# A change to a kernel

A Trainium2 kernel in Tile. Each change is traced through the code before it is run; then its result is given, and at the end why.

## The inputs

From the reference program:

~~~python
D_MODEL = 2048
BATCH = 1
SEQ = 512
DEPTH = 1
CHUNK = 64
N_MIXERS = 2
N_RWKV = (DEPTH + N_MIXERS - 1) // N_MIXERS
N_MAMBA = DEPTH // N_MIXERS
RWKV_HEAD = 64
RWKV_HEADS = D_MODEL // RWKV_HEAD
LORA_DECAY = 96
LORA_ICLR = 96
LORA_VALUE = 64
LORA_GATE = 256
GN_EPS = 64e-5
SSM_INNER = 2 * D_MODEL
SSM_HEAD = 64
SSM_HEADS = SSM_INNER // SSM_HEAD
SSM_GROUPS = 8
SSM_HPG = SSM_HEADS // SSM_GROUPS
SSM_STATE = 128
SSM_CONV = 4
SSM_BC = SSM_GROUPS * SSM_STATE
SSM_CONV_DIM = SSM_INNER + 2 * SSM_BC
SSM_PROJ = SSM_INNER + SSM_CONV_DIM + SSM_HEADS
FFN_HIDDEN = 5504
FFN_CONV = 3
RMS_EPS = 1e-6
N_MOD = 6
kernel_name = "rwkv7_mamba2_convffn_sandwich_adaln_trunk"
~~~

The reference program's inputs, by name, type and shape:

~~~text
x: float32 [1, 512, 2048]
c: float32 [1, 2048]
ada_w: float32 [2048, 12288]
ada_b: float32 [12288]
ada_table: float32 [1, 12288]
norm_mix_pre: float32 [1, 2048]
norm_mix_post: float32 [1, 2048]
norm_ffn_pre: float32 [1, 2048]
norm_ffn_post: float32 [1, 2048]
rwkv_mu: float32 [1, 6, 2048]
rwkv_w_rkv: float32 [1, 3, 2048, 2048]
rwkv_w0: float32 [1, 2048]
rwkv_w1: float32 [1, 2048, 96]
rwkv_w2: float32 [1, 96, 2048]
rwkv_a0: float32 [1, 2048]
rwkv_a1: float32 [1, 2048, 96]
rwkv_a2: float32 [1, 96, 2048]
rwkv_v0: float32 [0, 2048]
rwkv_v1: float32 [0, 2048, 64]
rwkv_v2: float32 [0, 64, 2048]
rwkv_g1: float32 [1, 2048, 256]
rwkv_g2: float32 [1, 256, 2048]
rwkv_k_k: float32 [1, 2048]
rwkv_k_a: float32 [1, 2048]
rwkv_r_k: float32 [1, 32, 64]
rwkv_ln_w: float32 [1, 2048]
rwkv_ln_b: float32 [1, 2048]
rwkv_w_o: float32 [1, 2048, 2048]
ssm_w_in: float32 [0, 2048, 10304]
ssm_conv_w: float32 [0, 4, 6144]
ssm_conv_b: float32 [0, 6144]
ssm_dt_bias: float32 [0, 64]
ssm_a_log: float32 [0, 64]
ssm_d: float32 [0, 64]
ssm_norm: float32 [0, 4096]
ssm_w_out: float32 [0, 4096, 2048]
ffn_w_in: float32 [1, 2048, 11008]
ffn_conv_w: float32 [1, 3, 11008]
ffn_conv_b: float32 [1, 11008]
ffn_w_out: float32 [1, 5504, 2048]
~~~

## The kernel

This version passes the check below. Parts that the changes do not touch are left out, as marked.

~~~python
from contextlib import ExitStack, nullcontext
import numpy as np
import concourse.bacc as bacc
import concourse.bass as bass
import concourse.tile as tile
from concourse import mybir
from concourse.bass_utils import run_bass_kernel_spmd
F32 = mybir.dt.float32
F32R = mybir.dt.float32r
AF = mybir.ActivationFunctionType
ALU = mybir.AluOpType
T = 512
P = 128
HD = 64
NC = T // HD
CH = 8
NL, NF = 4, 3
HS = (slice(0, T // 2), slice(T // 2, T))
ALL = slice(0, T)
KAPPA = float(np.exp(-0.5))
RMS_EPS = 1e-6
GN_EPS = 64e-5
VEC_D = ["b0", "b1", "b2", "b3", "b4", "b5", "t0", "t1", "t2", "t3", "t4", "t5", "npre", "npost", "fpre", "fpost",
         "mu0", "mu1", "mu2", "mu3", "mu4", "mu5", "w0", "a0", "kk", "ka", "rk", "lnw", "lnb", "c"]
VI = {n: i for i, n in enumerate(VEC_D)}
class Cfg:
    def __init__(self, D, F, LW, LA, LG):
        self.D, self.F, self.LW, self.LA, self.LG = D, F, LW, LA, LG
        self.KT = D // P
        self.FT = F // P
        self.GT = LG // P
        self.units = plan(self)
        self.nchunks = -(-len(self.units) // CH)
def out_passes(kt):
    sizes = []
    while kt:
        sizes.append(min(kt, 6 if kt > 4 else 4))
        kt -= sizes[-1]
    return sizes
def plan(g):
    KT, FT, GT = g.KT, g.FT, g.GT
    u = []
    nv0 = min(3, KT - 2) if KT > 2 else 0
    for kt in range(KT):
        u += [("w1", kt, 0), ("a1", kt, 0)] + [("g1", kt, j) for j in range(GT)]
        u += [("v", kt, b) for b in range(nv0)]
    for b in range(nv0, KT - 2):
        u += [("v", kt, b) for kt in range(KT)]
    u += [("v", kt, b) for kt in range(KT) for b in (KT - 2, KT - 1)]
    for b in range(KT - 2):
        u += [("k", kt, b) for kt in range(KT // 2)] + [("w2", 0, b), ("a2", 0, b)]
        u += [("k", kt, b) for kt in range(KT // 2, KT)]
    u += [(n, 0, KT - 2) for n in ("w2", "a2")]
    u += [("k", kt, b) for kt in range(KT) for b in (KT - 2, KT - 1)]
    u += [(n, 0, KT - 1) for n in ("w2", "a2")]
    for b in range(KT):
        u += [("r", kt, b) for kt in range(KT)]
        if b:
            u += [("g2", j, b - 1) for j in range(GT)]
    u += [("g2", j, KT - 1) for j in range(GT)]
    w0 = min(6, KT // 2)
    u += [("wo", kt, b) for b in (0, 1) for kt in range(w0)]
    u += [("wo", kt, b) for kt in range(w0, KT) for b in (0, 1)]
    for b in range(2, KT - NL):
        u += [("wo", kt, b) for kt in range(KT)]
    for _ in range(2):
        u += [("wo", kt, b) for b in range(KT - NL, KT) for kt in range(KT)]
    for _ in range(2):
        u += [("fi", kt, q * FT + j) for kt in range(KT) for j in range(NF) for q in (0, 1)]
    for j in range(NF, FT):
        u += [("fi", kt, q * FT + j) for q in (0, 1) for kt in range(KT)]
    b0 = 0
    for n in out_passes(KT):
        for _ in range(1 if b0 + n < KT else 2):
            u += [("fo", f, b) for f in range(FT) for b in range(b0, b0 + n)]
        b0 += n
    return u
def consts():
    i = np.arange(P)
    col = {}
    parts = []
    def add(name, a):
        col[name] = (sum(p.shape[1] for p in parts), a.shape[1])
        parts.append(a.astype(np.float32))
    h, m = i // HD, i % HD
    j = np.arange(HD)
    add("id64", (m[:, None] == j[None]).astype(np.float32))
    add("bo", (h[:, None] == h[None]).astype(np.float32))
    add("bo64", (h[:, None] == h[None]) / 64.0)
    add("cen", np.eye(P) - (h[:, None] == h[None]) / 64.0)
    strict = (j[None] < m[:, None]).astype(np.float32)
    add("m1", np.concatenate([strict, np.ones((P, HD)), strict], 1))
    incl = (m[:, None] <= j[None]).astype(np.float32)
    one = np.ones((P, HD), np.float32)
    hA = (h == 0)[:, None]
    add("m2", np.concatenate([np.where(hA, one, incl), np.where(hA, incl, one)], 1))
    add("mq0", np.concatenate([np.where(hA, one, incl), one], 1))
    add("mq1", np.concatenate([one, np.where(hA, incl, one)], 1))
    sc = np.ones((P, T), np.float32)
    sc[:, ::HD] = 0
    add("scan", sc)
    add("sel", (i % 32 == 0).astype(np.float32)[:, None])
    return np.concatenate(parts, 1), col
CONST, CCOL = consts()
def body(ctx, tc, g, ap):
    nc = tc.nc
    KT, FT, GT, D = g.KT, g.FT, g.GT, g.D
    V, S, G, PE = nc.vector, nc.scalar, nc.gpsimd, nc.tensor
    PSUM, DRAM = bass.MemoryType.PSUM, bass.MemoryType.DRAM
    cp = ctx.enter_context(tc.tile_pool(name="cp", bufs=1))
    wp = ctx.enter_context(tc.tile_pool(name="wp", bufs=1))
    pp = ctx.enter_context(tc.tile_pool(name="pp", bufs=1, space=PSUM))
    dp = ctx.enter_context(tc.tile_pool(name="dp", bufs=1, space=DRAM))
    def bank(i, shape=(P, T)):
        return pp.tile(list(shape), F32, tag=f"b{i}", name=f"bk{i}")
    def dram(name, shape):
        return dp.tile(list(shape), F32, tag=name, name=name)
    vec = cp.tile([P, len(VEC_D), KT], F32, name="vec")
    S.dma_start(vec, ap["vec"])
    fvec = cp.tile([P, 4, 2 * FT], F32, name="fvec")
    S.dma_start(fvec, ap["fvec"])
    ones = cp.tile([P, P], F32, name="ones")
    V.memset(ones, 1.0)
    def vc(name, kt):
        return vec[:, VI[name], kt:kt + 1]
    eps_r = cp.tile([P, 1], F32, name="eps_r")
    V.memset(eps_r, RMS_EPS)
    eps_g = cp.tile([P, 1], F32, name="eps_g")
    V.memset(eps_g, GN_EPS)
    bt = cp.tile([P, 6, KT], F32, name="bt")
    V.tensor_tensor(bt, vec[:, 0:6, :], vec[:, 6:12, :], ALU.add)
    oka = cp.tile([P, KT], F32, name="oka")
    V.tensor_scalar(oka, vec[:, VI["ka"], :], -1.0, 1.0, ALU.mult, ALU.add)
    csig = cp.tile([P, KT], F32, name="csig")
    S.activation(csig, vec[:, VI["c"], :], AF.Sigmoid)
    cs = cp.tile([P, KT], F32, name="cs")
    V.tensor_tensor(cs, csig, vec[:, VI["c"], :], ALU.mult)
    shm = cp.tile([P, KT], F32, name="shm")
    sm = cp.tile([P, KT], F32, name="sm")
    mods = {q: cp.tile([P, KT], F32, name=f"mod{q}") for q in (2, 3, 4, 5)}
    wst = {"load": 0, "split": 0, "use": 0, "raw": {}, "half": {}}
    def w_load():
        c = wst["load"]
        if c >= g.nchunks:
            return
        r = wp.tile([P, CH * P], F32, tag="wr", name="wr", bufs=3)
        nc.sync.dma_start(r, ap["w"][c])
        wst["raw"][c] = r
        wst["load"] = c + 1
    def w_split():
# ... lines 151 to 156 left out
        hi = wp.tile([P, n], F32R, tag="wh", name="wh", bufs=4)
        lo = wp.tile([P, n], F32R, tag="wl", name="wl", bufs=4)
# ... lines 159 to 162 left out
    def unit(*key):
        i = wst["use"]
        assert g.units[i] == key, (i, g.units[i], key)
        h = i // (CH // 2)
        while wst["load"] < min(g.nchunks, h // 2 + 3):
            w_load()
        while wst["split"] <= min(2 * g.nchunks - 1, h + 2):
            w_split()
        hi, lo = wst["half"][h]
        o = (i % (CH // 2)) * P
        wst["use"] = i + 1
        return hi[:, o:o + P], lo[:, o:o + P]
    sides, fast = [], []
    nt = [0]
    def tick():
        nt[0] += 1
        for s in list(sides):
            for _ in range(2 if s in fast and nt[0] % 2 else 1):
                if next(s, "end") == "end":
                    sides.remove(s)
                    break
    def drain(*gens):
        while any(s in sides for s in gens):
            tick()
    def mm3(out, key, x, start, stop, m=P, kp=P, cs=ALL):
        wh, wl = unit(*key)
        xh, xl = x
        PE.matmul(out[:, cs], wh[0:kp, 0:m], xh[0:kp, cs], start=start, stop=False)
        PE.matmul(out[:, cs], wh[0:kp, 0:m], xl[0:kp, cs], start=False, stop=False)
        PE.matmul(out[:, cs], wl[0:kp, 0:m], xh[0:kp, cs], start=False, stop=stop)
        tick()
    def split(pool, src, tag, bufs, parts=P, tagl=None):
        hi = pool.tile([P, T], F32R, tag=tag + "h", name=tag + "h", bufs=bufs)
        lo = pool.tile([P, T], F32R, tag=tag + "l", name=tag + "l", bufs=bufs)
        S.copy(hi[0:parts], src)
        V.tensor_tensor(lo[0:parts], src, hi[0:parts].bitcast(F32), ALU.subtract)
        return hi, lo
    def rstd(pool, acc, b, name):
        ps = bank(b)
        PE.matmul(ps, ones, acc, start=True, stop=True)
        return rstd_of(pool, ps, name)
    def rstd_of(pool, ps, name):
        r = pool.tile([P, T], F32, tag=name, name=name)
        S.activation(r, ps, AF.Ln, bias=eps_r, scale=1.0 / D)
        S.activation(r, r, AF.Exp, scale=-0.5)
        return r
    def exps(after, *acts):
        with tc.issue_after(after.ins):
            last = S.preload_act_table_set("natural_log_exp_and_others")
        for a in acts:
            with tc.issue_after(last.ins):
                last = S.activation(*a[0], **a[1])
        return last
    XB = KT + 1
    xp = ctx.enter_context(tc.tile_pool(name="xp", bufs=1))
    early = ExitStack()
    kp_ = early.enter_context(tc.tile_pool(name="kcp", bufs=1))
    cst = kp_.tile([P, CONST.shape[1]], F32, name="cst")
    S.dma_start(cst, ap["cst"])
    def K(name):
        o, n = CCOL[name]
        return cst[:, o:o + n]
    lp = early.enter_context(tc.tile_pool(name="lp", bufs=1))
# ... lines 226 to 231 left out
    d_y = [dram(f"d_y{i}", (P, T)) for i in range(KT)]
    d_x1 = [dram(f"d_x1{i}", (P, T)) for i in range(KT)]
    hp_stack = ExitStack()
    hp = hp_stack.enter_context(tc.tile_pool(name="hp", bufs=1))
    h_t = [hp.tile([P, T + 1], F32, tag=f"h{k}", name=f"h{k}") for k in range(KT)]
    s1 = ExitStack()
    sp = s1.enter_context(tc.tile_pool(name="sp", bufs=1))
    crep = sp.tile([P, KT, 32], F32, name="crep")
    V.tensor_copy(crep, cs.unsqueeze(2).to_broadcast([P, KT, 32]))
    ada_q = {}
    def ada_load(kt):
        if kt < KT:
            hs = []
            hk = -(-KT // 2)
            for q in range(0, KT, hk):
                t = sp.tile([P, hk, 2 * P], F32, tag="ada", name="ada", bufs=3)
                n = min(hk, KT - q)
                nc.sync.dma_start(t[:, 0:n], ap["ada1"][kt, :, q:q + n])
                hs += [t[:, i] for i in range(n)]
            ada_q[kt] = hs
    acc = sp.tile([P, T], F32, name="acc")
    for kt in range(KT):
# ... lines 254 to 256 left out
    for kt in range(KT):
# ... lines 258 to 260 left out
        else:
            sq = sp.tile([P, T], F32, tag="xn", name="sq", bufs=3)
# ... lines 263 to 265 left out
    def gemv(kt):
        if kt >= KT:
            return
        ps = bank(7)
        rows = ada_q.pop(kt)
        for q in range(KT):
            j = q % 4
            PE.matmul(ps[32 * j:32 * j + 32, 0:2 * P], crep[:, q], rows[q], start=q < 4, stop=q >= KT - 4)
        ev = sp.tile([P, 2 * P], F32, tag="ev", name="ev", bufs=2)
        n = min(4, KT) * 32
        S.copy(ev[0:n], ps[0:n, 0:2 * P])
        ada_q[("ev", kt)] = (ev, n)
    def gsel(kt):
        if kt >= KT:
            return
        ev, n = ada_q.pop(("ev", kt))
        ps = bank(7)
        for q in range(2):
            PE.matmul(ps[:, q:q + 1], ev[0:n, q * P:(q + 1) * P], K("sel")[0:n], start=True, stop=True)
        V.tensor_tensor(shm[:, kt:kt + 1], ps[:, 0:1], bt[:, 0, kt:kt + 1], ALU.add)
        V.tensor_tensor(sm[:, kt:kt + 1], ps[:, 1:2], bt[:, 1, kt:kt + 1], ALU.add)
        V.tensor_scalar(sm[:, kt:kt + 1], sm[:, kt:kt + 1], 1.0, vc("npre", kt), ALU.add, ALU.mult)
    def hslot():
        return (xp.tile([P, T], F32R, tag="xh", name="xh", bufs=XB), xp.tile([P, T], F32R, tag="xl", name="xl", bufs=XB))
    def split_to(hl, src):
        S.copy(hl[0], src)
        V.tensor_tensor(hl[1], src, hl[0].bitcast(F32), ALU.subtract)
        return hl
# ... lines 294 to 298 left out
    def pre(kt):
        if kt >= KT:
            return
        h = h_t[kt]
        xn = sp.tile([P, T], F32, tag="xn", name="xn", bufs=3)
        G.tensor_tensor(xn, h[:, 1:T + 1], rs1, ALU.mult)
        V.memset(h[:, 0:1], 0.0)
        S.activation(h[:, 1:T + 1], xn, AF.Identity, bias=shm[:, kt:kt + 1], scale=sm[:, kt:kt + 1])
        xxs[kt] = sp.tile([P, T], F32, tag="xx", name="xx", bufs=2)
        G.tensor_tensor(xxs[kt], h[:, 0:T], h[:, 1:T + 1], ALU.subtract)
# ... lines 309 to 313 left out
    for kt in range(KT):
# ... lines 315 to 317 left out
        def mixed(m):
            t = sp.tile([P, T], F32, tag="xm", name="xm", bufs=4)
            V.scalar_tensor_tensor(t, xx, vc(f"mu{m}", kt), h[:, 1:T + 1], ALU.mult, ALU.add)
            return t
# ... lines 322 to 334 left out
    for src, n, fn, dst in [(lbank[0], g.LW, AF.Tanh, d_th), (lbank[1], g.LA, AF.Copy, d_al)] + [
            (lbank[2 + j], P, AF.Sigmoid, d_sg[j]) for j in range(GT)]:
        t = sp.tile([P, T], F32, tag="xm", name="lr", bufs=4)
# ... lines 338 to 340 left out
    def ada_jobs(pool, vis, bk, pace, KS=2, bufs=2, eng=None, extra=0):
        eng = eng or V
        QC = min(512, D)
        nb = QC // P
        todo = [(vi, q, k0) for vi in vis for q in range(D // QC) for k0 in range(0, KT, KS)]
        got = {}
        done = []
        def fetch(i):
            if i < len(todo):
                vi, q, k0 = todo[i]
                got[i] = pool.tile([P, KS, QC], F32, tag="js", name="js", bufs=bufs)
                (G if eng is G else nc.sync).dma_start(got[i], ap["ada2"][vi - 2, q, :, k0:k0 + KS])
        def finish():
            vi, q, a = done.pop()
            ps = bank(bk)
            for b in range(nb):
                PE.matmul(ps[:, b:b + 1], a[:, b * P:(b + 1) * P], ones[:, 0:1], start=True, stop=True)
                yield
            V.tensor_tensor(mods[vi][:, q * nb:(q + 1) * nb], ps[:, 0:nb], bt[:, vi, q * nb:(q + 1) * nb], ALU.add)
        for i in range(bufs):
            fetch(i)
        yield
        t = 0
        for n, (vi, q, k0) in enumerate(todo):
            if k0 == 0:
                a = pool.tile([P, QC], F32, tag="ja", name="ja", bufs=1)
            w = got.pop(n)
            for i in range(KS):
                k = k0 + i
                if k == 0:
                    eng.tensor_scalar(a, w[:, i], cs[:, k:k + 1], None, ALU.mult)
                elif eng is G:
                    G.tensor_scalar(w[:, i], w[:, i], cs[:, k:k + 1], None, ALU.mult)
                    G.tensor_tensor(a, a, w[:, i], ALU.add)
                else:
                    eng.scalar_tensor_tensor(a, w[:, i], cs[:, k:k + 1], a, ALU.mult, ALU.add)
                if i == KS - 1:
                    fetch(n + bufs)
                if k0 >= KT // 2 and done:
                    yield from finish()
                t += 1
                yield
                if t % pace[0] < pace[1]:
                    yield
                for _ in range(extra):
                    yield
            if k0 + KS >= KT:
                done.append((vi, q, a))
        for _ in range(6):
            yield
        yield from finish()
    vp_stack = ExitStack()
    vp = vp_stack.enter_context(tc.tile_pool(name="vp", bufs=1))
    def v_out(ps, b):
        vs = vp.tile([P, T], F32, tag="vs", name="vs", bufs=2)
        S.copy(vs, ps)
        G.dma_start(d_v[b], vs)
        yield
        tp = bank(2 + b % 2)
        for q in range(T // P):
            PE.matmul(tp[:, q * P:(q + 1) * P], vs[:, q * P:(q + 1) * P], K("cen"), start=True, stop=True)
        vt = vp.tile([P, T // P, P], F32, tag="vt", name="vt", bufs=2)
        V.tensor_copy(vt, tp.rearrange("p (q c) -> p q c", c=P))
        G.dma_start(d_vt[b].rearrange("(q p) c -> p q c", p=P), vt)
        yield
    def x_rest():
        for kt in range(KT):
            h = h_t[kt]
            xx = vp.tile([P, T], F32, tag="xx", name="xx", bufs=2)
            V.tensor_tensor(xx, h[:, 0:T], h[:, 1:T + 1], ALU.subtract)
            for m, d in ((1, d_xk), (0, d_xr)):
                t = vp.tile([P, T], F32, tag=f"xm{m}", name="xm", bufs=2)
                V.scalar_tensor_tensor(t, xx, vc(f"mu{m}", kt), h[:, 1:T + 1], ALU.mult, ALU.add)
                G.dma_start(d[kt], t)
                yield
    xrest = x_rest()
    sides.append(xrest)
    jobs = ada_jobs(vp, (4,), 7, (4, 1), 1)
# ... lines 419 to 421 left out
    sides += vouts
    def kinner(name, b, x, ps, cs=ALL):
        for kt in range(KT):
            mm3(ps, (name, kt, b), x[kt], kt == 0, kt == KT - 1, cs=cs)
        return ps
    for b in range(nv0, KT - 2):
        ps = kinner("v", b, xv, bank(b % 2))
# ... lines 429 to 435 left out
    def next_x(dst, x, kt):
        t = lp.tile([P, T], F32, tag="rl", name="rl", bufs=3)
        nc.sync.dma_start(t, dst[kt])
        x[kt] = split_to(hslot(), t)
    def kouter(name, blocks, banks, x, after=None):
        ps = [bank(b) for b in banks]
        for kt in range(KT):
            for i, b in enumerate(blocks):
                mm3(ps[i], (name, kt, b), x[kt], kt == 0, kt == KT - 1)
            if after:
                after(kt)
        return ps
# ... lines 448 to 453 left out
        for _ in o:
# ... lines 455 to 458 left out
    lop = early.enter_context(tc.tile_pool(name="lop", bufs=1))
    ip = early.enter_context(tc.tile_pool(name="ip", bufs=1))
    sc = early.enter_context(tc.tile_pool(name="sc", bufs=1))
    ss_stack = ExitStack()
    pool_of = [ss_stack.enter_context(tc.tile_pool(name="scn1", bufs=1))]
    def c2(tag, bufs=1, shape=(P, NC, HD)):
        return pool_of[0].tile(list(shape), F32, tag=tag, name=tag, bufs=bufs)
    BND = [c2(f"bnd{i}", 1, (P, NC, 3, HD)) for i in range(2)]
    AB = c2("Ab", 1, (P, NC, P))
# ... lines 468 to 470 left out
    def lasting(tag, shape):
        return sc.tile(list(shape), F32, tag=tag, name=tag)
    TT, BH = lasting("tt", (P, NC, P)), lasting("bh", (P, NC, P))
    RI = lasting("ri", (P, 2, NC, HD))
    LH = [lasting(f"lh{i}", (P, NC, P)) for i in range(2)]
    RH = [lasting(f"rh{i}", (P, 2, NC, HD)) for i in range(2)]
    def fixed_parts():
        V.memset(TT, 0.0)
        yield
        V.memset(BH, 0.0)
        for i, hv in enumerate(HV):
            idb = K("id64")[hv].unsqueeze(1).to_broadcast([HD, NC, HD])
            yield
            V.tensor_copy(LH[i][hv, :, i * HD:i * HD + HD], idb)
            yield
            V.tensor_copy(RH[i][hv, 1 - i], idb)
            yield
            V.tensor_copy(RI[hv, 1 - i], idb)
    fixed = fixed_parts()
    lor = {}
    def lora_load(name, d, n):
        t = lp.tile([P, T], F32, tag="rl", name="rl", bufs=3)
        nc.sync.dma_start(t[0:n], d[0:n])
        lor[name] = split(lop, t[0:n], "lo" + name[-1], 1, n)
    lora_load("w0", d_th, g.LW)
    lora_load("w1", d_al, g.LA)
    d_bnd = [dram(f"d_bnd{i}", (P, NC, 3, HD)) for i in range(KT)]
# ... lines 498 to 500 left out
    BP = 4 if KT % 4 == 0 else 2
    NB = KT // BP
    BLK = BP * 32
    d_tn = [dram(f"d_tn{i}", (BP, 2, 2, NC, 32, 32)) for i in range(NB)]
    d_tt = [dram(f"d_tt{i}", (BP, 2, 2, NC, 32, 32)) for i in range(NB)]
    HV = (slice(0, HD), slice(HD, P))
    def flat(t):
        return t.rearrange("p c i -> p (c i)")
    prior = []
    def stage1(p, kps, zps):
        kf = kps
        sw = c2("sw")
# ... lines 513 to 517 left out
        sq = c2("sq")
# ... lines 519 to 525 left out
        E = c2("v", 2, (P, NC, HD + 1))
        V.memset(E[:, :, 0:1], 1.0)
        yield
        Ei = c2("Ei")
# ... lines 530 to 532 left out
        rs = c2("sq")
        V.tensor_scalar(flat(rs), ssp, 1e-24, None, ALU.max)
        yield
        with tc.issue_after(ei.ins):
            S.activation(rs, rs, AF.Ln)
            prior[:] = [S.activation(rs, rs, AF.Exp, scale=-0.5)]
        kp = c2("kp")
        V.tensor_tensor(flat(kp), flat(f), kf, ALU.mult)
        G.dma_start(d_kp[p], kp)
        G.dma_start(d_e[p], E[:, :, 1:HD + 1])
        bnd = BND[p % 2]
        yield
        kk = c2("kkn")
        V.scalar_tensor_tensor(flat(kk), kf, vc("kk", p), flat(rs), ALU.mult, ALU.mult)
        for i, hv in enumerate(HV):
            V.tensor_tensor(bnd[hv, :, 2 - 2 * i], kp[hv], Ei[hv], ALU.mult)
        yield
        for i, hv in enumerate(HV):
            V.scalar_tensor_tensor(AB[hv, :, HD - i * HD:P - i * HD], kk[hv], -1.0, E[hv, :, 0:HD], ALU.mult, ALU.mult)
        b = c2("cs")
        V.tensor_tensor(flat(b), flat(kk), flat(a), ALU.mult)
        for i, hv in enumerate(HV):
            V.tensor_tensor(bnd[hv, :, 2 * i], b[hv], Ei[hv], ALU.mult)
        G.dma_start(d_bnd[p], bnd)
# ... lines 557 to 566 left out
    def inverse(n):
        A = ip.tile([P, 32, 32], F32, tag="ia", name="ia")
        X = ip.tile([P, 32, 32], F32, tag="ix", name="ix")
        t = ip.tile([P, 32 * 8 + 16], F32, tag="it", name="it")
        for _ in range(8):
# ... lines 572 to 583 left out
        for _ in range(8):
# ... lines 585 to 596 left out
        yield
    def load_a(p):
        n, q = p // BP, p % BP
        rhs = c2("rhs", 1, (P, NC, P))
        ab = c2("sw", 1, (P, NC, 32))
        for i, hv in enumerate(HV):
            nc.sync.dma_start(rhs[hv], d_gs[p][hv, :, HD * i:HD * i + P])
            o = 2 * HD * (1 - i)
            nc.sync.dma_start(ab[i * HD + 32:i * HD + 64], d_gs[p][i * HD + 32:i * HD + 64, :, o:o + 32])
        tn = c2("tn", 1, (P, NC, 32))
        for h in range(2):
            nc.sync.dma_start(tn[h * HD:h * HD + 32], d_tn[n][q, h, 0].rearrange("c i j -> i c j"))
            for d in range(2):
                o = h * HD + d * 32
                nc.sync.dma_start(TT[o:o + 32, :, o:o + 32], d_tt[n][q, h, d].rearrange("c i j -> i c j"))
        return rhs, ab, tn
    def load_b(p):
        for i, hv in enumerate(HV):
            nc.sync.dma_start(BH[hv, :, HD - i * HD:P - i * HD], d_bnd[p][hv, :, 2 * i])
        E = c2("Ei")
        nc.sync.dma_start(E, d_e[p])
        kp = c2("kp")
        nc.sync.dma_start(kp, d_kp[p])
        return E, kp
    def load_v(p, h):
        t = svs[h] = c2(f"sv{h}", 1, (P, NC // 2, 2, HD))
        vt = d_vt[p][h * T // 2:(h + 1) * T // 2].rearrange("(c t) (h i) -> h t c i", t=HD, i=HD)
        nc.sync.dma_start(t[HD:P, :, 0], vt[0])
        nc.sync.dma_start(t[0:HD, :, 1], vt[1])
        if h == 0:
            V.memset(t[0:HD, 0, 0], 0.0)
            V.memset(t[HD:P, 0, 1], 0.0)
    def solve(p):
        rhs, ab, tn = ld_a.pop(p)
        up = bank(3, (P, NC, 32))
        us = c2("us", 1, (P, NC, 32))
        for c in range(NC):
            for h in range(2):
                lo = slice(h * HD + 32, h * HD + 64)
                PE.matmul(up[h * HD:h * HD + 32, c], ab[lo, c], TT[lo, c, lo], start=True, stop=True)
        S.copy(us[0:32], up[0:32])
        S.copy(us[64:96], up[64:96])
        yield
        yield
        wz = bank(3, (P, NC, 32))
        for c in range(NC):
            for h in range(2):
                hi = slice(h * HD, h * HD + 32)
                PE.matmul(wz[hi, c], tn[hi, c], us[hi, c], start=True, stop=True)
        V.tensor_copy(TT[0:32, :, 32:64], wz[0:32])
        V.tensor_copy(TT[64:96, :, 96:128], wz[64:96])
        yield
        yield
        for c0 in (0, 4):
            hb = bank(4 if c0 else 3, (P, 4, P))
            for c in range(c0, c0 + 4):
                PE.matmul(hb[:, c - c0], TT[:, c], rhs[:, c], start=True, stop=True)
            cp_ = V.tensor_copy if c0 else S.copy
            cp_(LH[0][HV[1], c0:c0 + 4], hb[HV[1]])
            cp_(LH[1][HV[0], c0:c0 + 4], hb[HV[0]])
            yield
            yield
        if p + 1 < KT:
            ld_a[p + 1] = load_a(p + 1)
    def transfer():
        for p in range(KT):
            while not queue:
                yield
            while p >= 2 and p - 2 not in bonused:
                yield
            rsb = queue.pop(0)
            E, kp = ld_b.pop(p)
            v = c2("v")
            nc.sync.dma_start(v, d_v[p])
            el = c2("el", 2, (P, NC))
            V.tensor_copy(el, E[:, :, HD - 1])
            for i, hv in enumerate(HV):
                V.tensor_tensor(RI[hv, i], rsb[hv], E[hv], ALU.mult)
                S.copy(RH[i][hv, i], RI[hv, i])
            yield
            rkr = c2("sq")
            V.scalar_tensor_tensor(flat(rkr), flat(rsb), vc("rk", p), flat(kp), ALU.mult, ALU.mult)
            taken.add(p)
            yield
            for c0 in (0, 4):
                gb = bank(5 if c0 else 3, (P, 4, 2, HD))
                for c in range(c0, c0 + 4):
                    PE.matmul(gb[:, c - c0], BH[:, c], RI[:, :, c], start=True, stop=True)
                for i in range(2):
                    o = HV[1 - i]
                    V.tensor_tensor(RH[i][o, :, c0:c0 + 4].rearrange("p q c i -> p c q i"), gb[o],
                                    K("m2")[o].rearrange("p (q i) -> p q i", i=HD).unsqueeze(1).to_broadcast([HD, 4, 2, HD]), ALU.mult)
                yield
                yield
            grammed.add(p)
            bb = bank(2)
            PE.matmul(bb, K("bo"), flat(rkr), start=True, stop=True)
            bv = c2("bv", 2)
            V.tensor_tensor(flat(bv), bb, flat(v), ALU.mult)
            yield
            qzs = [None, None]
            for h in range(2):
                while at[0] < 8 * (p - 1) + 4 + 4 * h:
                    yield
                qzs[h] = [c2(f"qz{i}{h}", 1, (P, 2, NC // 2, HD)) for i in range(2)]
                for i in range(2):
                    qb = bank(4 + i, (P, 4, 2, HD))
                    for c in range(4):
                        PE.matmul(qb[:, c], LH[i][:, 4 * h + c], RH[i][:, :, 4 * h + c], start=True, stop=True)
                    V.tensor_tensor(qzs[h][i].rearrange("p q c i -> p c q i"), qb,
                                    K(f"mq{i}").rearrange("p (q i) -> p q i", i=HD).unsqueeze(1).to_broadcast([P, 4, 2, HD]), ALU.mult)
                    yield
                ready[(p, h)] = (qzs[h], el, bv)
            if p + 1 < KT:
                for i, hv in enumerate(HV):
                    nc.sync.dma_start(LH[i][hv, :, HD - i * HD:P - i * HD], d_bnd[p + 1][hv, :, 2 - 2 * i])
                ld_b[p + 1] = load_b(p + 1)
                yield from solve(p + 1)
    def chain():
        for p in range(KT):
            yp = bank((7, 1)[p % 2])
            for c in range(NC):
                while (p, c // 4) not in ready:
                    yield
                qz, el, bv = ready[(p, c // 4)]
                sv, q = svs[c // 4][:, c % 4], c % 4
                if c < NC - 1:
                    sb = bank(6, (P, HD))
                    for i, hv in enumerate(HV):
                        PE.matmul(sb[hv], qz[i][:, 1 - i, q], sv[:, i], start=True, stop=True)
                    sn = svs[(c + 1) // 4][:, (c + 1) % 4]
                    for i, hv in enumerate(HV):
                        if c % 2:
                            V.tensor_scalar(sn[hv, i], sb[hv], el[hv, c:c + 1], None, ALU.mult)
                        else:
                            S.activation(sn[hv, i], sb[hv], AF.Copy, scale=el[hv, c:c + 1])
                for i, hv in enumerate(HV):
                    PE.matmul(yp[hv, c * HD:(c + 1) * HD], sv[:, i], qz[i][:, i, q], start=True, stop=True)
                at[0] += 1
                if c % 4 == 3 and p + 1 < KT:
                    load_v(p + 1, c // 4)
                yield
                yield
            tail = norm(p, yp, bv)
            next(tail)
            sides.append(tail)
    def norm(p, yp, bv):
        sqy = c2("sqy")
        sqi = S.activation(flat(sqy), yp, AF.Square)
        yield
        vb = bank(2)
        PE.matmul(vb, K("bo64"), flat(sqy), start=True, stop=True)
        rs = c2("sqy")
        exps(sqi, ((flat(rs), vb, AF.Ln), dict(bias=eps_g)), ((rs, rs, AF.Exp), dict(scale=-0.5)))
        yield
        cen = rs
        V.scalar_tensor_tensor(flat(cen), yp, vc("lnw", p), flat(rs), ALU.mult, ALU.mult)
        V.scalar_tensor_tensor(flat(cen), flat(bv), vc("lnb", p), flat(cen), ALU.add, ALU.add)
        bonused.add(p)
        while p not in zgs:
            yield
        y = c2("y")
# ... lines 759 to 761 left out
    def lora2(p):
        zw, za = bank(2), bank(3)
        mm3(zw, ("w2", 0, p), lor["w0"], True, True, kp=g.LW)
        mm3(za, ("a2", 0, p), lor["w1"], True, True, kp=g.LA)
        return zw, za
    sides.append(fixed)
    inv = [inverse(n) for n in range(NB)]
    begun = set()
    def invert_ready(done):
        for n in range(NB):
            if n not in begun and done >= (n + 1) * BP:
                begun.add(n)
                sides.append(inv[n])
    s1_of = None
    kb = (0, 1, 7)
    for b in range(KT - 2):
        ps = bank(kb[b % 3])
        for kt in range(KT):
# ... lines 780 to 796 left out
    def last_two():
        yield from s1_of
        yield from stage1(KT - 1, pk[1], z)
    s1_last = last_two()
# ... lines 801 to 805 left out
    yx = [None] * KT
    def gate(p):
        while len(normed) < p - 1:
            tick()
        zg = bank(2)
        for j in range(GT):
            mm3(zg, ("g2", j, p), lor["g" + str(j)], j == 0, j == GT - 1)
        zgs[p] = c2("zg", 2)
        S.copy(flat(zgs[p]), zg)
    ld_a, ld_b = {}, {}
    queue, normed, bonused, taken, grammed = [], set(), set(), set(), set()
    svs, at, ready = [None, None], [0], {}
    s2_a, s2_b = transfer(), chain()
    for b in range(KT):
        ps = bank(0 if b else kb[KT % 3])
        for kt in range(KT):
            mm3(ps, ("r", kt, b), xr[kt], kt == 0, kt == KT - 1)
            if b == KT - 1 and kt < KT - 3:
                next_x(d_y, yx, kt)
        if b:
            gate(b - 1)
        else:
            drain(s1_last)
            invert_ready(KT)
            drain(fixed)
            ss_stack.close()
            pool_of[0] = ss_stack.enter_context(tc.tile_pool(name="scn2", bufs=1))
            jp = pool_of[0]
            drain(inv[0])
            ld_a[0], ld_b[0] = load_a(0), load_b(0)
            for i, hv in enumerate(HV):
                nc.sync.dma_start(LH[i][hv, :, HD - i * HD:P - i * HD], d_bnd[0][hv, :, 2 - 2 * i])
            for _ in solve(0):
                pass
            load_v(0, 0)
            load_v(0, 1)
            sides.extend((s2_a, s2_b))
            jobs = ada_jobs(jp, (2,), 2, (1, 1), 1, 2, G, 2)
            sides.append(jobs)
        drain(inv[min(b + 1, KT - 1) // BP])
        while len(taken) < b - 1:
            tick()
        rsb = sc.tile([P, NC, HD], F32, tag="rsb", name="rsb", bufs=2)
        S.copy(flat(rsb), ps)
        queue.append(rsb)
    gate(KT - 1)
    po = [bank(0), None]
    w0 = min(6, KT // 2)
    for kt in range(w0):
        if yx[kt] is None:
            next_x(d_y, yx, kt)
        mm3(po[0], ("wo", kt, 0), yx[kt], kt == 0, False)
    while len(grammed) < KT:
        tick()
    po[1] = bank(3)
    for kt in range(w0):
        mm3(po[1], ("wo", kt, 1), yx[kt], kt == 0, False)
    for kt in range(w0, KT):
        if kt + 2 < KT and yx[kt + 2] is None and kt + 3 < KT:
            next_x(d_y, yx, kt + 2)
        if kt == KT - 2:
            next_x(d_y, yx, kt)
        if kt == KT - 1:
            drain(s2_a, s2_b)
            while len(normed) < KT:
                tick()
            next_x(d_y, yx, kt)
        for i in range(2):
            mm3(po[i], ("wo", kt, i), yx[kt], kt == 0, kt == KT - 1)
    drain(jobs)
    ss_stack.close()
    early.close()
    ap_ = ctx.enter_context(tc.tile_pool(name="actp", bufs=1))
    def spare(i, name):
        return ap_.tile([P, T], F32, tag=f"act{FT - 1 - i}", name=name)
    gm, sf, gf = (cp.tile([P, KT], F32, name=n) for n in ("gm", "sf", "gf"))
# ... lines 882 to 885 left out
    xts, sqs, hts, hus = ([spare(KT + o + i, n) for i in range(m)] for o, m, n in (
        (4, 6, "xt"), (10, 2, "osq"), (12, 2, "ht"), (14, 2, "hu")))
    def block_out(b, ps, acc, dst, sq, cs=ALL):
        S.copy(dst[:, cs], ps[:, cs])
        if b == 0:
            S.activation(acc[:, cs], ps[:, cs], AF.Square)
        else:
            S.activation(sq[:, cs], ps[:, cs], AF.Square)
            V.tensor_tensor(acc[:, cs], acc[:, cs], sq[:, cs], ALU.add)
    def rstd_to(r, acc, b, cs):
        ps = bank(b)
        PE.matmul(ps[:, cs], ones, acc[:, cs], start=True, stop=True)
        S.activation(r[:, cs], ps[:, cs], AF.Ln, bias=eps_r, scale=1.0 / D)
        S.activation(r[:, cs], r[:, cs], AF.Exp, scale=-0.5)
# ... lines 900 to 902 left out
        cs = HS[h]
        for kt in range(min(4, KT)):
# ... lines 905 to 907 left out
        for kt in range(KT):
# ... lines 909 to 923 left out
        for kt in range(KT):
# ... lines 925 to 937 left out
                G.dma_start(d_x1[kt], yo[kt])
                yield
    for b in range(KT - NL):
        ps = po[b] if b < 2 else kinner("wo", b, yx, bank(2 + b % 2))
        yo[b] = spare(b, "yo")
        block_out(b, ps, acc1, yo[b], sqs[b % 2])
        if b == 1:
            jobs = ada_jobs(ap_, (3,), 7, (1, 1), 1, 3)
            sides.append(jobs)
    for b in range(KT - NL, KT):
        yo[b] = spare(b, "yo")
    halves = [between(0), between(1)]
# ... lines 950 to 962 left out
    def conv(ps, c, tag):
        u = ap_.tile([P, T], F32, tag=tag, name=tag, bufs=2)
        S.activation(u, ps, AF.Identity, bias=fvec[:, 3, c:c + 1], scale=fvec[:, 2, c:c + 1])
        V.scalar_tensor_tensor(u[:, 1:T], ps[:, 0:T - 1], fvec[:, 1, c:c + 1], u[:, 1:T], ALU.mult, ALU.add)
        V.scalar_tensor_tensor(u[:, 2:T], ps[:, 0:T - 2], fvec[:, 0, c:c + 1], u[:, 2:T], ALU.mult, ALU.add)
        return u
    def hidden(j, pg, pv):
        ug = conv(pg, j, "ug")
        S.activation(ug, ug, AF.Silu)
        uv = conv(pv, FT + j, "uv")
        act[j] = ap_.tile([P, T], F32, tag=f"act{j}", name="act")
        V.tensor_tensor(act[j], ug, uv, ALU.mult)
    order = (2, 3, 6, 4, 5, 0, 1)
    pf = [bank(order[i]) for i in range(2 * NF)]
    for h in range(2):
        for kt in range(KT):
# ... lines 979 to 984 left out
    jobs = ada_jobs(ap_, (5,), 7, (8, 7), 1, 3)
# ... lines 986 to 997 left out
    acc2 = ap_.tile([P, T], F32, name="acc2")
    rs4 = ap_.tile([P, T], F32, name="rs4")
    fo = [None] * KT
    def last(h, b):
        cs = HS[h]
        rstd_to(rs4, acc2, b, cs)
        yield
        for kt in range(KT):
            if h:
                xt = ap_.tile([P, T], F32, tag=f"act{kt % FT}", name="x1t")
            else:
                xt = ap_.tile([P, T], F32, tag="uv", name="x1t", bufs=2)
            nc.sync.dma_start(xt[:, cs], d_x1[kt][:, cs])
            e = G if h and kt % 4 == 3 else V
            if e is V:
                V.scalar_tensor_tensor(fo[kt][:, cs], fo[kt][:, cs], gf[:, kt:kt + 1], rs4[:, cs], ALU.mult, ALU.mult)
            else:
                S.activation(fo[kt][:, cs], fo[kt][:, cs], AF.Copy, scale=gf[:, kt:kt + 1])
                G.tensor_tensor(fo[kt][:, cs], fo[kt][:, cs], rs4[:, cs], ALU.mult)
            e.tensor_tensor(xt[:, cs], fo[kt][:, cs], xt[:, cs], ALU.add)
            nc.sync.dma_start(ap["out"][kt, :, cs], xt[:, cs])
            yield
    b0 = 0
    nb = 0
    for n in out_passes(KT):
        end = b0 + n == KT
        for h in range(2 if end else 1):
            cs = HS[h] if end else ALL
            pf = [bank((nb + i) % 8) for i in range(n)]
            nb += n
            ahl = {}
            for f in range(FT):
                for e in range(f, min(f + 3, FT)):
                    if e not in ahl:
                        ahl[e] = hslot()
                        S.copy(ahl[e][0][:, cs], act[e][:, cs])
                        V.tensor_tensor(ahl[e][1][:, cs], act[e][:, cs], ahl[e][0][:, cs].bitcast(F32), ALU.subtract)
                for i in range(n):
                    mm3(pf[i], ("fo", f, b0 + i), ahl[f], f == 0, f == FT - 1, cs=cs)
                del ahl[f]
            for i in range(n):
                b = b0 + i
                if h == 0:
                    fo[b] = xp.tile([P, T], F32, tag="xh" if b % 2 else "xl", name="fo", bufs=XB)
                sq = ap_.tile([P, T], F32, tag="ug", name="osq", bufs=2)
                block_out(b, pf[i], acc2, fo[b], sq, cs)
            if end:
                tail = last(h, (nb + 4) % 8)
                if h:
                    for _ in tail:
                        pass
                else:
                    sides.append(tail)
        b0 += n
    while sides:
        tick()
WMAP = [("w1", "rwkv_w1"), ("a1", "rwkv_a1"), ("g1", "rwkv_g1"), ("w2", "rwkv_w2"), ("a2", "rwkv_a2"), ("g2", "rwkv_g2"),
        ("wo", "rwkv_w_o"), ("fi", "ffn_w_in"), ("fo", "ffn_w_out")]
def layout(x):
    D, F = x["x"].shape[-1], x["ffn_w_out"].shape[1]
    g = Cfg(D, F, x["rwkv_w1"].shape[2], x["rwkv_a1"].shape[2], x["rwkv_g1"].shape[2])
    KT, FT = g.KT, g.FT
# ... lines 1060 to 1082 left out
def kernel(**inputs):
    g, arrays = layout({n: np.asarray(v) for n, v in inputs.items()})
    nc = bacc.Bacc("TRN2", target_bir_lowering=False, num_devices=1)
    ap = {n: nc.dram_tensor(n, v.shape, mybir.dt.from_np(v.dtype), kind="ExternalInput").ap() for n, v in arrays.items()}
    ap["out"] = nc.dram_tensor("out", (g.KT, P, T), F32, kind="ExternalOutput").ap()
    with tile.TileContext(nc, schedule_with_timeline_sim=True) as tc:
        with ExitStack() as ctx:
            body(ctx, tc, g, ap)
    r = run_bass_kernel_spmd(nc, [arrays], core_ids=[0])
    out = r.results[0]["out"]
    return np.ascontiguousarray(out.reshape(g.D, T).T)[None]
~~~

## The check

Each version is built for the chip and then run in the instruction-level simulator with its race detector on. The run must end, and the outputs must be finite and agree with the reference within bounds. A version can fail by a data race, a semaphore race, a deadlock, NaN or inf, wrong values, a read of memory that it has not written, or a refusal by the build. The simulator fills memory that was never written with NaN and refuses most reads of bytes that still belong to an earlier tile. Tile gives a tile its slot at its first write; tiles of one tag take their slots in the order in which the code first writes them, while other ready work may be reordered; a deadlock over slots is found when the kernel is built.

## Change 1, to the kernel above

~~~diff
--- before.py
+++ after.py
@@ -15,6 +15,7 @@
 NC = T // HD
 CH = 8
 NL, NF = 4, 3
+BW, W0, N2 = 4, 2, 1
 HS = (slice(0, T // 2), slice(T // 2, T))
 ALL = slice(0, T)
 KAPPA = float(np.exp(-0.5))
@@ -37,6 +38,8 @@
         sizes.append(min(kt, 6 if kt > 4 else 4))
         kt -= sizes[-1]
     return sizes
+def first_out(kt):
+    return max(1, kt - W0), 2 + N2
 def plan(g):
     KT, FT, GT = g.KT, g.FT, g.GT
     u = []
@@ -57,11 +60,11 @@
         u += [("r", kt, b) for kt in range(KT)]
         if b:
             u += [("g2", j, b - 1) for j in range(GT)]
-    u += [("g2", j, KT - 1) for j in range(GT)]
-    w0 = min(6, KT // 2)
-    u += [("wo", kt, b) for b in (0, 1) for kt in range(w0)]
-    u += [("wo", kt, b) for kt in range(w0, KT) for b in (0, 1)]
-    for b in range(2, KT - NL):
+    w0, n0 = first_out(KT)
+    u += [("wo", kt, 0) for kt in range(w0)] + [("g2", j, KT - 1) for j in range(GT)]
+    u += [("wo", kt, b) for b in range(1, n0) for kt in range(w0)]
+    u += [("wo", kt, b) for kt in range(w0, KT) for b in range(n0)]
+    for b in range(n0, KT - NL):
         u += [("wo", kt, b) for kt in range(KT)]
     for _ in range(2):
         u += [("wo", kt, b) for b in range(KT - NL, KT) for kt in range(KT)]
@@ -714,7 +717,7 @@
                 yield from solve(p + 1)
     def chain():
         for p in range(KT):
-            yp = bank((7, 1)[p % 2])
+            yp = bank((1, 7)[p % 2])
             for c in range(NC):
                 while (p, c // 4) not in ready:
                     yield
@@ -816,63 +819,69 @@
     queue, normed, bonused, taken, grammed = [], set(), set(), set(), set()
     svs, at, ready = [None, None], [0], {}
     s2_a, s2_b = transfer(), chain()
+    opened, jobs = [], []
+    def begin():
+        while s1_last in sides:
+            yield
+        invert_ready(KT)
+        while fixed in sides or inv[0] in sides:
+            yield
+        ss_stack.close()
+        pool_of[0] = ss_stack.enter_context(tc.tile_pool(name="scn2", bufs=1))
+        opened.append(True)
+        ld_a[0], ld_b[0] = load_a(0), load_b(0)
+        for i, hv in enumerate(HV):
+            nc.sync.dma_start(LH[i][hv, :, HD - i * HD:P - i * HD], d_bnd[0][hv, :, 2 - 2 * i])
+        for _ in range(BW):
+            yield
+        yield from solve(0)
+        load_v(0, 0)
+        load_v(0, 1)
+        jobs.append(ada_jobs(pool_of[0], (2,), 2, (1, 1), 1, 2, G, 2))
+        sides.extend((s2_a, s2_b, jobs[0]))
     for b in range(KT):
-        ps = bank(0 if b else kb[KT % 3])
+        ps = bank((kb[KT % 3], kb[(KT - 2) % 3])[b] if b < 2 else 0)
         for kt in range(KT):
             mm3(ps, ("r", kt, b), xr[kt], kt == 0, kt == KT - 1)
             if b == KT - 1 and kt < KT - 3:
                 next_x(d_y, yx, kt)
-        if b:
+        if b == 0:
+            sides.append(begin())
+        else:
+            while not opened:
+                tick()
             gate(b - 1)
-        else:
-            drain(s1_last)
-            invert_ready(KT)
-            drain(fixed)
-            ss_stack.close()
-            pool_of[0] = ss_stack.enter_context(tc.tile_pool(name="scn2", bufs=1))
-            jp = pool_of[0]
-            drain(inv[0])
-            ld_a[0], ld_b[0] = load_a(0), load_b(0)
-            for i, hv in enumerate(HV):
-                nc.sync.dma_start(LH[i][hv, :, HD - i * HD:P - i * HD], d_bnd[0][hv, :, 2 - 2 * i])
-            for _ in solve(0):
-                pass
-            load_v(0, 0)
-            load_v(0, 1)
-            sides.extend((s2_a, s2_b))
-            jobs = ada_jobs(jp, (2,), 2, (1, 1), 1, 2, G, 2)
-            sides.append(jobs)
         drain(inv[min(b + 1, KT - 1) // BP])
         while len(taken) < b - 1:
             tick()
         rsb = sc.tile([P, NC, HD], F32, tag="rsb", name="rsb", bufs=2)
         S.copy(flat(rsb), ps)
         queue.append(rsb)
-    gate(KT - 1)
-    po = [bank(0), None]
-    w0 = min(6, KT // 2)
-    for kt in range(w0):
-        if yx[kt] is None:
-            next_x(d_y, yx, kt)
-        mm3(po[0], ("wo", kt, 0), yx[kt], kt == 0, False)
-    while len(grammed) < KT:
-        tick()
-    po[1] = bank(3)
-    for kt in range(w0):
-        mm3(po[1], ("wo", kt, 1), yx[kt], kt == 0, False)
+    w0, n0 = first_out(KT)
+    po = [None] * n0
+    for b in range(n0):
+        if b == 1:
+            while len(grammed) < KT:
+                tick()
+            gate(KT - 1)
+        if b == 2:
+            while (KT - 1, 1) not in ready:
+                tick()
+        po[b] = bank((0, 3, 5, 4)[b])
+        for kt in range(w0):
+            if yx[kt] is None:
+                while kt not in normed:
+                    tick()
+                next_x(d_y, yx, kt)
+            mm3(po[b], ("wo", kt, b), yx[kt], kt == 0, False)
     for kt in range(w0, KT):
-        if kt + 2 < KT and yx[kt + 2] is None and kt + 3 < KT:
-            next_x(d_y, yx, kt + 2)
-        if kt == KT - 2:
-            next_x(d_y, yx, kt)
-        if kt == KT - 1:
-            drain(s2_a, s2_b)
-            while len(normed) < KT:
-                tick()
-            next_x(d_y, yx, kt)
-        for i in range(2):
-            mm3(po[i], ("wo", kt, i), yx[kt], kt == 0, kt == KT - 1)
-    drain(jobs)
+        while kt not in normed:
+            tick()
+        next_x(d_y, yx, kt)
+        for b in range(n0):
+            mm3(po[b], ("wo", kt, b), yx[kt], False, kt == KT - 1)
+    drain(s2_a, s2_b)
+    drain(jobs[0])
     ss_stack.close()
     early.close()
     ap_ = ctx.enter_context(tc.tile_pool(name="actp", bufs=1))
@@ -938,7 +947,7 @@
                 G.dma_start(d_x1[kt], yo[kt])
                 yield
     for b in range(KT - NL):
-        ps = po[b] if b < 2 else kinner("wo", b, yx, bank(2 + b % 2))
+        ps = po[b] if b < n0 else kinner("wo", b, yx, bank((2, 6)[b % 2]))
         yo[b] = spare(b, "yo")
         block_out(b, ps, acc1, yo[b], sqs[b % 2])
         if b == 1:
~~~

### Trace

1. The diff in order.
 - Constants `BW, W0, N2 = 4, 2, 1`, and `first_out(16)` = (14, 3).
 - `plan`: wo block 0 for kt 0..13 comes before the last g2 pair. Blocks 1 and 2 for kt 0..13 follow, then kt 14, 15 over three blocks, then blocks 3..11.
 - `chain`: `yp` banks change from (7, 1) to (1, 7).
 - The setup after r block 0 becomes a side generator `begin` (pool scn1 to scn2, loads, `solve(0)`, jobs).
 - r block banks: 1, 7, then 0. The waits `drain(s1_last)`, `drain(fixed)` and `drain(inv[0])` go, and `while not opened` arrives.
 - wo start: `po` has three banks (0, 3, 5), with waits on `normed`, `grammed` and `ready`.
 - Later wo blocks use banks 2 and 6, with `b < n0`.

2. Unit order. The code uses ("wo", 0..13, 0), then `gate(15)` uses ("g2", 0..1, 15), then blocks 1 and 2 for kt 0..13, then kt 14 and 15 with b = 0, 1, 2. `kinner` follows for b = 3..11. The plan lists exactly this. No side generator in the printed lines calls `unit`. The assert in `unit` holds.

3. Start flags. In the last part `mm3(po[b], ..., False, kt == KT - 1)` passes start False, and each `po[b]` was opened with `kt == 0` at kt 0. Each of banks 0, 3 and 5 holds one group. No other group is opened in them, as step 5 shows.

4. Banks around `begin`. r block 0 is in kb[1] = 1, block 1 in kb[2] = 7, later blocks in 0. Does `yp(0)` in bank 1 meet block 0? `rsb(0)` is copied right after `drain(inv[0])`, while the chain starts at least 12 ticks after the opening, so the copy comes first. Does `yp(1)` in bank 7 meet block 1? It is written only after `ready[(1, 0)]`, which needs `rsb(1)` in `queue`, so that copy is also first. Block 2 in bank 0 starts after `opened`, so after `s1_last`. Whether `stage1(14)` has finished with its bank before r block 1 lies partly in left-out lines.

5. Banks of `po`. Bank 0 has no user in `transfer`, `chain`, `norm` or `solve`. Bank 3 is last used by the gram of p = 15, and `len(grammed) < KT` waits for it. Bank 5 is last used by qz of (15, 1), and `(KT - 1, 1) not in ready` waits for that. `gate(15)` now comes after 14 norms. `norm(15)` alone waits for `zgs[15]`, and block 0 needs only norms 0..13, so there is no circular wait.

6. The pool switch inside a side. `begin` waits for `s1_last`, `fixed` and `inv[0]` before `ss_stack.close()`. `inverse` tiles come from `ip`, and `gate(0)` takes "zg" only after `opened`. This closes.

7. Reads of `d_y`. In the wo part each `next_x` stands behind `while kt not in normed`. One reader is unchanged: `if b == KT - 1 and kt < KT - 3: next_x(d_y, yx, kt)`, for kt 0..12 inside r block 15. It has no wait of its own. Has `norm(12)` been issued by then? It depends on how many ticks the sides have had, and `begin` moved their start. The ticks have to be counted.

8. Side pace. Yields of `transfer` per p: RI 1, rkr 1, gram 4, bv 1, qz 4, `solve(p + 1)` 2+2+4 = 8, in total 19. If p is first stepped at tick s, `ready[(p, 0)]` is set at s+9 and the chain runs c = 0 in that tick, c = 7 at s+23, and creates the tail at s+25. `norm` resumes at s+26 and s+27, so `normed` gains p at s+27 or later (its last lines are left out). The `at` waits do not bind: the chain ends p-1 before `transfer` asks for it. Neither s2_a nor s2_b can be in `fast`, since the lines after their creation are printed and add none.

9. Main pace. One r block is 16 ticks plus 2 in `gate`: 18. Count from the start of block 1. Before the change the sides were added there, so p = 12 starts at 1 + 228 = 229 and is normed at 256. Block 15 starts at 14*18 = 252, and `next_x(d_y, yx, 12)` comes after 13 more ticks, at 265. That order was right by 9 ticks.

10. After the change. `begin` can open at tick 1 at the earliest, or in the last tick of `drain(inv[0])`. Then come `BW` = 4 yields and the 8 of `solve(0)`, and only then `sides.extend((s2_a, s2_b, jobs[0]))`. `tick` walks `list(sides)`, so their first step is one tick later. The delay d is at least 12. `norm(12)` lands at 256 + d, at least 268, against a read at 265. If opening is late and `while not opened` stalls the main path, d relative to it reaches about 28.

11. Do the gates repair this? At b = 14 `gate(13)` asks for `len(normed) >= 12`, so norms 0..11, the last at 237 + d. If that gate binds (d above about 13), the read of kt = 12 comes 2 + 13 = 15 ticks later, at 252 + d. `norm(12)` needs 19 ticks after `norm(11)`: 256 + d. It is still missing by 4. The wait `len(taken) < b - 1` at b = 14 asks only that p = 12 be taken, at about s+1, and does not help. Without a binding gate step 10 applies.

12. Other stalls. `drain(inv[...])` at b = 3, 7 and 11 could hold the main path back while the sides catch up. `inverse` is partly left out. `inv[3]` has roughly 180 ticks before b = 11, so a stall there looks unlikely but is not excluded. Nothing printed after b = 11 stalls other than the gates.

13. Effect. `nc.sync.dma_start(t, dst[kt])` on `d_y[12]` is traced before any write of that DRAM tile, so no dependency on `norm(12)` can be recorded. The tile is read with nothing written in it. `yx[12]` is then not None, so the guarded path never reloads it, and all wo blocks would use it. Earlier entries are in time: kt = 11 needs 237 + d against 264, or against the gate time, which already includes `norm(11)`.

14. Weighing. Units, banks, groups and the pool switch hold in the printed lines. The fault met first is expected to be the unguarded `next_x(d_y, yx, 12)` in r block 15, a read of a never-written tile. It is fixed by program order and not by a schedule. NaN downstream would be its consequence. The remaining doubt is the tick count in left-out lines.

Verdict before the run: it reads memory that it has not written, or goes out of bounds (chance of passing: 17 in 100).

### Result

The version produced NaN or inf.

~~~text
NonfiniteError: d_y12_181 has 65536 nan elements, 100%
~~~

## Trying a fix

Steps 7 to 13 found it: `d_y12_181` is `d_y[12]`, and 65536 = 128 × 512 is its whole tile. The early read in r block 15 must require `kt in normed`; the guarded load in the `wo` loop fetches whatever is skipped.

~~~diff
--- before.py
+++ after.py
@@ -844,5 +844,5 @@
         for kt in range(KT):
             mm3(ps, ("r", kt, b), xr[kt], kt == 0, kt == KT - 1)
-            if b == KT - 1 and kt < KT - 3:
+            if b == KT - 1 and kt < KT - 3 and kt in normed:
                 next_x(d_y, yx, kt)
         if b == 0:
~~~

Every `d_y` read now stands behind `normed`, likely set after the write in the left-out lines. A skipped entry stays None and is loaded in `wo` block 0, where `norm(12)` already has `zgs[12]`, so that wait ends. Sixteen `yx` pairs fit the `XB` = 17 slots, and no tick is added in r block 15. The remaining risk is a second fault hidden by the NaN, in the bank reuse or the left-out lines. Chance of passing: 85 in 100.

The patched version passed the check.

The pass confirms that no unwritten `d_y` row is read now; the patched version was not run on a chip. The patch cures the fault, since the skipped load is issued only after `normed` holds its row. Given up is the early load of any unfinished row, row 12 included. "likely set after the write" rests on left-out lines. A wait on `normed` before that same `next_x`, which was not run, should also do, since `gate(12)` has set `zgs[12]` by then and the wait can end.

## Why change 1 failed

A load from a DRAM tile can be ordered only behind a write that the code has already issued, so the write has to come first in the program. This follows from the code and the check. Before the change `gate(13)` covered rows 0 to 11, but no wait protected the early load of row 12; only the pace of the side generators did. On a chip (not run) the same order would feed stale DRAM bytes to every `wo` block, so it would be harmed too.

The trace in hindsight. The trace named the right fault; the check reported it under NaN or inf, not under the class that the verdict named. Steps 7 to 11 and 13 decided it. Step 12's guess that `inv[3]` does not stall rested on `inverse`, partly left out, and step 8's "or later" on `norm`. The failing run settles that no stall rescued row 12. The pass of the patched version clears, for the simulator, step 4's doubt about `stage1(14)` and its bank.

To carry over. When a change shifts the pace of a side generator against the main path, as moving setup into one does, recount for each unguarded read on the main path how many ticks its producer now lags, or guard the read. Here a margin of 9 ticks met a delay of at least 12.
